# A change to a kernel

A Trainium2 kernel in Tile. Each change is traced through the code before it is run; then its result is given, and at the end why.

## The inputs

From the reference program:

~~~python
D_MODEL = 1024
BATCH = 1
SEQ = 512
DEPTH = 2
RET_HEADS = 4
RET_DK = 128
RET_DV = 128
FOX_HEADS = 8
FOX_DH = 64
D_FF = 2816
CHUNK = 128
Q_BLOCK = 128
ROPE_BASE = 10000.0
EPS = 1e-6
RET_QK = RET_HEADS * RET_DK
RET_V = RET_HEADS * RET_DV
FOX_W = FOX_HEADS * FOX_DH
IN_SPLITS = (RET_QK, RET_QK, RET_V, RET_V, FOX_W, FOX_W, FOX_W, FOX_HEADS, D_MODEL, D_MODEL)
IN_COLS = sum(IN_SPLITS)
kernel_name = "hybrid_retention_forgetting_attention_macaron"
_drawn_inputs = setup_inputs
def setup_inputs(seed: int = 0) -> dict:
    key = jax.random.key(seed)
    ks = jax.random.split(key, 16)
    f32 = jnp.float32
    def nrm(k, shape, fan_in):
        return jax.random.normal(k, shape, f32) * (fan_in ** -0.5)
    def gain(k, shape):
        return 1.0 + 0.02 * jax.random.normal(k, shape, f32)
    return {
        "x": jax.random.normal(ks[0], (BATCH, SEQ, D_MODEL), f32),
        "norm_ffn1": gain(ks[1], (DEPTH, D_MODEL)),
        "w_ffn1_in": nrm(ks[2], (DEPTH, D_MODEL, 2 * D_FF), D_MODEL),
        "w_ffn1_out": nrm(ks[3], (DEPTH, D_FF, D_MODEL), D_FF),
        "norm_mix": gain(ks[4], (DEPTH, D_MODEL)),
        "w_in": nrm(ks[5], (DEPTH, D_MODEL, IN_COLS), D_MODEL),
        "b_forget": jax.random.uniform(ks[6], (DEPTH, FOX_HEADS), f32, minval=1.0, maxval=4.0),
        "ret_norm": gain(ks[7], (DEPTH, RET_V)),
        "w_o_ret": nrm(ks[8], (DEPTH, RET_V, D_MODEL), RET_V),
        "w_o_fox": nrm(ks[9], (DEPTH, FOX_W, D_MODEL), FOX_W),
        "w_out": nrm(ks[10], (DEPTH, D_MODEL, D_MODEL), D_MODEL),
        "norm_ffn2": gain(ks[11], (DEPTH, D_MODEL)),
        "w_ffn2_in": nrm(ks[12], (DEPTH, D_MODEL, 2 * D_FF), D_MODEL),
        "w_ffn2_out": nrm(ks[13], (DEPTH, D_FF, D_MODEL), D_FF),
        "norm_final": gain(ks[14], (D_MODEL,)),
    }
def setup_inputs(seed=0):
    import zlib
    import numpy as np
    out = dict(_drawn_inputs(seed))
    spreads = {}
    factors = {'norm_ffn1': 3.833,
     'norm_mix': 2.747,
     'ret_norm': 6.456,
     'norm_ffn2': 5.226,
     'norm_final': 2.872}
    for name, (base, spread) in spreads.items():
        noise = np.random.default_rng([zlib.crc32(name.encode()), seed]).standard_normal(out[name].shape)
        drawn = base * np.exp(spread * noise) if base else spread * noise
        out[name] = __import__('jax').numpy.asarray(drawn.astype(out[name].dtype))
    for name, factor in factors.items():
        out[name] = (out[name] * factor).astype(out[name].dtype)
    return out
~~~

## The kernel

This version passes the check below. Parts that the changes do not touch are left out, as marked.

~~~python
from contextlib import ExitStack
import concourse.bass as bass
from concourse import mybir
from concourse._compat import with_exitstack
F32 = mybir.dt.float32
FR = mybir.dt.float32r
AF = mybir.ActivationFunctionType
ALU = mybir.AluOpType
AX = mybir.AxisListType
PSUM = bass.MemoryType.PSUM
DRAM = bass.MemoryType.DRAM
P = 128
T = 512
D = 1024
KD = D // P
TB = T // P
DEPTH = 2
DFF = 2816
NFF = DFF // P
FF_PARTS = (((0, 4), (4, 4)), ((8, 4), (12, 4)), ((16, 2), (18, 4)))
FF_FIRST = (((2, 4),), ((6, 4), (10, 4)), ((14, 4), (18, 4)))
FF_PAIRED = (((0, 4), (4, 2)), ((6, 4), (10, 4)), ((14, 4), (18, 4)))
RH = 4
FH = 8
FD = 64
EPS = 1e-6
NEG = -1e30
C_RQ, C_RK, C_RV, C_RG = 0, 512, 1024, 1536
C_FQ, C_FK, C_FV, C_FF = 2048, 2560, 3072, 3584
C_GR, C_GF = 3592, 4616
SLOTS = {
    "x": 8, "g": 6, "r": 3, "a": 8, "p": 3, "t": 5,
}
PAIRS = {"xh": 8, "v": 4, "o": 4, "y": 4, "qk": 4}
WB = 3
@with_exitstack
def trunk(
    ctx: ExitStack,
    tc,
    x,
    norm_ffn1,
    w_ffn1_in,
    w_ffn1_out,
    norm_mix,
    w_in,
    b_forget,
    ret_norm,
    w_o_ret,
    w_o_fox,
    w_out,
    norm_ffn2,
    w_ffn2_in,
# ... lines 53 to 60 left out
):
    nc = tc.nc
    V, S, G, PE = nc.vector, nc.scalar, nc.gpsimd, nc.tensor
    const = ctx.enter_context(tc.tile_pool(name="const", bufs=1))
    wp = ctx.enter_context(tc.tile_pool(name="wp", bufs=1))
    sp = ctx.enter_context(tc.tile_pool(name="sp", bufs=1))
    tp = ctx.enter_context(tc.tile_pool(name="tp", bufs=2))
    dp = ctx.enter_context(tc.tile_pool(name="dp", bufs=2, space=DRAM))
    ps = ctx.enter_context(tc.tile_pool(name="ps", bufs=1, space=PSUM))
    def st(tag, name, dt=F32):
        return sp.tile([P, T], dt, tag=tag, bufs=SLOTS[tag], name=name)
    def st2(tag, name, dt=FR):
        return sp.tile([P, 2 * T], dt, tag=tag, bufs=PAIRS[tag], name=name)
    def hl(tag, name):
        t = st2(tag, name)
        return t[:, 0:T], t[:, T:2 * T]
    def wide(name, dt=F32):
        return sp.tile([P, 10 * P], dt, tag="wide", bufs=3, name=name)
    def small(shape, name, dt=F32, bufs=2):
        return tp.tile(shape, dt, tag=name, bufs=bufs, name=name)
    def pst(tag, bufs, name):
        return ps.tile([P, T], F32, tag=tag, bufs=bufs, name=name)
    def acc(name, other=False):
        return pst("lg", 2, name) if other else pst("acc", 3, name)
    def load(dst, src):
        nc.sync.dma_start(dst, src)
    ident = const.tile([P, P], F32, name="ident")
    load(ident, c_ident)
    NV = 6 * KD + DEPTH * 4
    gcol = const.tile([P, P], F32, name="gcol")
    ncol = const.tile([P, P], F32, name="ncol")
    ones = const.tile([P, 1], F32, name="ones")
    G.memset(ones, 1.0)
    mhalf = const.tile([P, TB], F32, name="mhalf")
    G.memset(mhalf, -0.5)
    mask = const.tile([P, P], F32, name="mask")
    def gain(n, l, m):
        c = (n * DEPTH + l) * KD + m
        return gcol[:, c:c + 1]
    def ngain(n, l, m):
        c = (n * DEPTH + l) * KD + m
        return ncol[:, c:c + 1]
    def rgain(l, h):
        c = 6 * KD + l * 4 + h
        return gcol[:, c:c + 1]
    def gains(a, b, parts):
        gvec = st("t", "gvec")[:, 0:P]
        G.memset(gvec, 0.0)
        for r, v in parts:
            v = v.rearrange("l (m p) -> (l m) p", p=P)
            load(gvec[r:r + v.shape[0]], v)
        o = pst("pt", 2, "gT")
        PE.transpose(o[:, 0:P], gvec, ident)
        V.tensor_copy(gcol[:, a:b], o[:, a:b])
        V.tensor_scalar(
            out=ncol[:, a:b], in0=o[:, a:b], scalar1=-1.0, scalar2=None, op0=ALU.mult
        )
    def rest_of_constants():
        gains(DEPTH * KD, NV, (
            (DEPTH * KD, norm_mix), (2 * DEPTH * KD, norm_ffn2), (6 * KD, ret_norm),
        ))
        load(mask, c_mask)
    xs = [st("x", f"x{m}") for m in range(KD)]
    xH, xL = [None] * KD, [None] * KD
    sqa = [None, None]
    def split(src, hi, lo, lo_eng=None):
        S.copy(hi, src)
        (lo_eng or V).tensor_tensor(out=lo, in0=src, in1=hi.bitcast(F32), op=ALU.subtract)
    def rows(w, r0, r1, c0, c1):
        return w[r0:r1, c0:c1].rearrange("(k p) c -> p k c", p=P)
    def halves(nm, dims, idx):
        n = dims[0] * dims[1]
        res = []
        for i, a in enumerate(idx):
            h = wp.tile([P, 1024], FR, tag="wH", bufs=WB, name=f"wH_{nm}{i}")
            lo = wp.tile([P, 1024], FR, tag="wL", bufs=WB, name=f"wL_{nm}{i}")
            h3, l3 = (
                x[:, 0:n].rearrange("p (k c) -> p k c", k=dims[0]) for x in (h, lo)
            )
            split(a, h3, l3)
            res.append((h3, l3))
        return res
    def staged(nm, parts, nk, nc_):
        w = wp.tile([P, 2048], F32, tag="wst", bufs=2, name=f"wst_{nm}")
        w = w[:, 0:nk * nc_].rearrange("p (k c) -> p k c", k=nk)
        for ks, cs, src in parts:
            load(w[:, ks, cs], src)
        return w
    ALL = slice(None)
    last_mm = [None]
    def pair(nm, parts, nk=KD):
        w = staged(nm, parts, nk, 2 * P)
        return halves(nm, (nk, P), [w[:, :, j * P:(j + 1) * P] for j in range(2)])
    def cols2(w, c, r0=0, r1=D):
        return [(ALL, ALL, rows(w, r0, r1, c, c + 2 * P))]
    def mm3(o, wh, wl, mh, ml, first, last):
        PE.matmul(o, wh, mh, start=first, stop=False)
        PE.matmul(o, wh, ml, start=False, stop=False)
        PE.matmul(o, wl, mh, start=False, stop=last)
    def proj(o, w, mvH, mvL, k0=0, nk=KD, first=True, last=True):
        h, lo = w
        for k in range(nk):
            mm3(
                o, h[:, k0 + k], lo[:, k0 + k], mvH[k], mvL[k],
                first and k == 0, last and k == nk - 1,
            )
    def proj_tok(o, b, w, k0, nk, last_k, mvH, mvL):
        h, lo = w
        bs = slice(b * P, (b + 1) * P)
        for k in range(nk):
            kk = k0 + k
            PE.matmul(o, mvH[kk][:, bs], h[:, k], start=kk == 0, stop=False)
            PE.matmul(o, mvH[kk][:, bs], lo[:, k], start=False, stop=False)
            last_mm[0] = PE.matmul(
                o, mvL[kk][:, bs], h[:, k], start=False, stop=kk == last_k
            ).ins
    def square(src, i):
        sq = st("r" if i < 2 else "t", "sq")
        S.activation(sq, src, AF.Square)
        if i < 2:
            sqa[i] = sq
        else:
            G.dma_start(sqa[i % 2], sq, accum_op=ALU.add)
        if i == KD - 1:
            V.tensor_tensor(out=sqa[0], in0=sqa[0], in1=sqa[1], op=ALU.add)
    def prep(n, l, m):
        g = gain(n, l, m)
        src = xs[m]
        xH[m], xL[m] = hl("xh", f"xh{m}")
        S.activation(xH[m], src, AF.Copy, scale=g)
        V.scalar_tensor_tensor(
            out=xL[m], in0=src, scalar=g, in1=xH[m].bitcast(F32),
            op0=ALU.mult, op1=ALU.subtract,
        )
        square(src, m)
    forms = {}
    FORM_TAGS = ("y",) * 2 + ("xh",) * 8 + ("o",) * 4
    FIRST_TAGS = ("y",) * 2 + ("o",) * 4 + ("v",) * 4 + ("qk",) * 4
    tags = [None]
    def scaled(h, lo, src, g):
        S.activation(h, src, AF.Copy, scale=g)
        V.scalar_tensor_tensor(
            out=lo, in0=src, scalar=g, in1=h.bitcast(F32), op0=ALU.mult, op1=ALU.subtract
        )
    def prep_forms(n, l, k):
        prep_blocks(n, l, k)
        prep_sums(n, l, k)
        square(xs[k], 2 * k)
        square(xs[k + 4], 2 * k + 1)
    def prep_blocks(n, l, k, first=False):
        if k == 0:
            tags[0] = iter(FIRST_TAGS if first else FORM_TAGS)
            forms.clear()
        x1, x2 = xs[k], xs[k + 4]
        H2 = T // 2
        b2 = st2(next(tags[0]), f"b2_{k}")
        scaled(b2[:, 0:T], b2[:, T:2 * T], x2, gain(n, l, k + 4))
        if k % 2 == 0:
            forms["n1", k // 2] = st2(next(tags[0]), f"n1_{k}")
        n1 = forms["n1", k // 2][:, (k % 2) * T:(k % 2 + 1) * T]
        scaled(n1[:, 0:H2], n1[:, H2:T], x1[:, 0:H2], ngain(n, l, k))
        for q in range(2):
            def at(t, c):
                return t[:, c + q * P:c + (q + 1) * P]
            forms["b21", k, q] = at(b2, 0), at(b2, T)
            forms["b22", k, q] = at(b2, H2), at(b2, T + H2)
            forms["n11", k, q] = at(n1, 0), at(n1, H2)
    def prep_sums(n, l, k):
        x1, x2 = xs[k], xs[k + 4]
        H2 = T // 2
        b1 = st("t", "b1")
        S.activation(b1, x1, AF.Copy, scale=gain(n, l, k))
        mt = wide("mt")[:, 0:2 * T]
        m1, m2, m3, m4 = (mt[:, i * H2:(i + 1) * H2] for i in range(4))
        V.tensor_tensor(out=m1, in0=b1[:, 0:H2], in1=b1[:, H2:T], op=ALU.subtract)
        V.scalar_tensor_tensor(
            out=m2, in0=x2[:, H2:T], scalar=gain(n, l, k + 4), in1=m1, op0=ALU.mult, op1=ALU.add
        )
        V.scalar_tensor_tensor(
            out=m3, in0=x2[:, H2:T], scalar=ngain(n, l, k + 4), in1=b1[:, H2:T],
            op0=ALU.mult, op1=ALU.add,
        )
        V.scalar_tensor_tensor(
            out=m4, in0=x2[:, 0:H2], scalar=gain(n, l, k + 4), in1=m2,
            op0=ALU.mult, op1=ALU.subtract,
        )
        mh, ml = st2(next(tags[0]), f"mh{k}"), st2(next(tags[0]), f"ml{k}")
        split(mt, mh, ml)
        for q in range(2):
            def at(t, c):
                return t[:, c + q * P:c + (q + 1) * P]
            for i in range(4):
                forms[f"m{i + 1}", k, q] = at(mh, i * H2), at(ml, i * H2)
    def to_dram(cols, n, nm):
        o = pst("pt", 2, f"{nm}T")
        PE.transpose(o[0:n, 0:P], cols, ident)
        sb = small([P, P], "rowsT")
        V.tensor_copy(sb[0:n], o[0:n, 0:P])
        d = dp.tile([n, P], F32, tag=f"d{n}", name=f"{nm}_d")
        load(d, sb[0:n])
        return d
    def bcast(row, tag, nm):
        t = st(tag, nm)
        load(t, row.to_broadcast([P, T]))
        return t
    def flat(d):
        return d.rearrange("(o b) t -> o (b t)", o=1)
    def rstd(src, count, nm, tag="pt", bufs=2):
        o = pst(tag, bufs, f"{nm}s")
        for b in range(TB):
            PE.matmul(o[:, b:b + 1], src[:, b * P:(b + 1) * P], ones, start=True, stop=True)
        return rpow(o[:, 0:TB], count, nm)
    def rpow(sums, count, nm):
        n = sums.shape[1]
        ms, r = small([P, n], f"ms{nm}"), small([P, n], f"rs{nm}")
        V.tensor_scalar(
            out=ms, in0=sums, scalar1=1.0 / count, scalar2=EPS, op0=ALU.mult, op1=ALU.add
        )
        G.tensor_tensor(out=r, in0=ms, in1=mhalf[:, 0:n], op=ALU.pow)
        return r
    def stats():
        rtok = rstd(sqa[0], D, "x")
        return rtok, bcast(flat(to_dram(rtok, TB, "r")), "r", "R")
    U_TAGS = ("g",) * 3 + ("p",) + ("a",) * 4
    places = {}
    def new_places(tags):
        places.update(zip(("A12", "A11", "S1", "S3", "A22", "free"), ("wst", "wst") + tags))
    def next_places():
        p = dict(places)
        places.update({
            "A12": p["free"], "A11": p["S1"], "S1": p["S3"], "S3": p["A11"], "A22": p["A12"],
            "free": p["A22"],
        })
    def wtile(w, i):
        tag = w if i % 4 else "y"
        pool, bufs = (wp, WB) if i % 4 else (sp, PAIRS["y"])
        return pool.tile([P, 1024], FR, tag=tag, bufs=bufs, name=f"{w}_{i}")
    ring = [0]
    def ffn_group(w, f, n, todo, rtok, aside):
        cw = n * P
        nk = 1024 // cw
        nh = 4 // nk
        ca, cb = f * P, DFF + f * P
        def v3(t):
            return t.rearrange("p (k c) -> p k c", k=nk)
        def place(nm, tag=None):
            tag = tag or places[nm]
            nm = f"{nm}_{f}"
            if tag == "wst":
                t = wp.tile([P, 2048], F32, tag="wst", bufs=2, name=f"wst_{nm}")
                return [t[:, s * 1024:(s + 1) * 1024] for s in range(nh)]
            if tag == "a":
                return [st("a", f"{nm}_{s}") for s in range(2 * nh)]
            return [st2(tag, f"{nm}_{s}", F32) for s in range(nh)]
        def piece(ts, r, c, s):
            n = 4 // len(ts)
            return (
                ts[s].rearrange("p (k c) -> p k c", k=n),
                rows(w, r + s * n * P, r + (s + 1) * n * P, c, c + cw),
            )
        def plain(ts, r, c):
            for s, t in enumerate(ts):
                load(*piece(ts, r, c, s))
            return ts
        def summed(ts, r0, c0, r1, c1):
            for s, t in enumerate(ts):
                load(*piece(ts, r0, c0, s))
                G.dma_start(*piece(ts, r1, c1, s), accum_op=ALU.add)
            return ts
        K2 = 4 * P
        raw = {}
        raw["A12"] = plain(place("A12"), K2, ca)
        raw["A11"] = plain(place("A11"), 0, ca)
        raw["S1"] = summed(place("S1", aside), 0, cb, K2, cb)
        raw["S3"] = summed(place("S3", aside), 0, ca, 0, cb)
        raw["A22"] = plain(place("A22"), K2, cb)
        next_places()
        def weights(nm):
            res = []
            for s in range(nh):
                h, lo = wtile("wH", ring[0]), wtile("wL", ring[0])
                ring[0] += 1
                ts = raw[nm]
                n = len(ts) // nh
                for i in range(n):
                    c = slice(i * 1024 // n, (i + 1) * 1024 // n)
                    split(ts[s * n + i], h[:, c], lo[:, c])
                res.append((v3(h), v3(lo)))
            return res
        def mm(*args, **kw):
            last_mm[0] = PE.matmul(*args, skip_group_check=True, **kw).ins
        def step(nm, form, banks, first):
            wh = weights(nm)
            for q in range(2):
                o = banks[q][:, 0:cw]
                for k in range(4):
                    h, lo = (x[:, k % nk] for x in wh[k // nk])
                    sh, sl = forms[form, k, q]
                    mm(o, sh, h, start=first and k == 0, stop=False)
                    mm(o, sh, lo, start=False, stop=False)
                    mm(o, sl, h, start=False, stop=k == 3)
        def more(nm, by, out):
            n = max(len(raw[nm]), len(raw[by]))
            def bit(ts, s):
                m = n // len(ts)
                z = ts[0].shape[1] // m
                return ts[s // m][:, s % m * z:(s % m + 1) * z]
            for s in range(n):
                V.tensor_tensor(
                    out=bit(raw[out], s), in0=bit(raw[nm], s), in1=bit(raw[by], s), op=ALU.add
                )
            raw[nm + by] = raw[out]
        def halves_of(t):
            return [t[:, q * T:q * T + cw] for q in range(2)]
        Y = [acc("Y0"), pst("po", 1, "Y1")]
        step("A12", "b21", Y, True)
        X = [acc("X0"), acc("X1")]
        step("A11", "n11", X, True)
        for go in todo[0:1]:
            go()
        c1 = halves_of(wide("c1"))
        for q in range(2):
            S.copy(c1[q], X[q][:, 0:cw])
            V.tensor_tensor(out=c1[q], in0=Y[q][:, 0:cw], in1=c1[q], op=ALU.subtract)
        more("S1", "A11", "A11")
        step("S1A11", "m2", X, False)
        for go in todo[1:]:
            go()
        d = halves_of(wide("d"))
        for q in range(2):
            S.copy(d[q], X[q][:, 0:cw])
        with tc.issue_after(last_mm[0]):
            r = rtok()
        W = [acc("W0", True), acc("W1", True)]
        step("S1", "m1", W, True)
        for q in range(2):
            S.activation(c1[q], c1[q], AF.Silu, scale=r[:, q:q + 1])
        step("S3", "m3", X, False)
        e = [st("t", f"e{q}")[:, 0:cw] for q in range(2)]
        for q in range(2):
            S.copy(e[q], X[q][:, 0:cw])
            V.tensor_tensor(out=e[q], in0=e[q], in1=W[q][:, 0:cw], op=ALU.subtract)
        more("S1A11", "A12", "A12")
        step("S1A11A12", "b22", W, False)
        for q in range(2):
            V.tensor_tensor(out=d[q], in0=W[q][:, 0:cw], in1=d[q], op=ALU.subtract)
            S.activation(d[q], d[q], AF.Silu, scale=r[:, 2 + q:3 + q])
            V.scalar_tensor_tensor(
                out=d[q], in0=e[q], scalar=r[:, 2 + q:3 + q], in1=d[q],
                op0=ALU.mult, op1=ALU.mult,
            )
        step("A22", "m4", X, False)
        for q in range(2):
            V.scalar_tensor_tensor(
                out=c1[q], in0=X[q][:, 0:cw], scalar=r[:, q:q + 1], in1=c1[q],
                op0=ALU.mult, op1=ALU.mult,
            )
        return [c1[0], c1[1], d[0], d[1]]
    def turned(ub, j, u):
        o = pst("pt", 2, "uT")
        for b in range(TB):
            PE.transpose(o[:, b * P:(b + 1) * P], ub[b][:, j * P:(j + 1) * P], ident)
        tag = U_TAGS[len(u)]
        h, lo = st(tag, "uH", FR), st(tag, "uL", FR)
        split(o, h, lo)
        u.append((h, lo))
    def ffn_in(rtok, w, groups, aside, u):
        todo = []
        ring[0] = 0
        for i, (f, n) in enumerate(groups):
            ub = ffn_group(w, f, n, todo, rtok, aside if i == 0 else None)
            todo = [
                lambda ub=ub, js=js: [turned(ub, j, u) for j in js]
                for js in (range(0, n // 2), range(n // 2, n))
            ]
        return todo
    def ffn_plain(w, mk):
        u, sil = [], []
        cha = mk(w, 0)
        chb = mk(w, DFF, True)
        for k in range(4):
            prep_blocks(0, 0, k, True)
        for k in range(2):
            prep_sums(0, 0, k)
        rtok = rpow(sums(), D, "x")
        R = bcast(flat(to_dram(rtok, TB, "r")), "r", "R")
        for jj in range(2):
            o = acc("pa")
            proj(o, cha[jj], xH, xL)
            t = st("t", "t1")
            V.tensor_tensor(out=t, in0=o, in1=R, op=ALU.mult)
            s = st("p", "sil")
            S.activation(s, t, AF.Silu)
            sil.append(s)
        for jj in range(2):
            o = acc("pb", True)
            proj(o, chb[jj], xH, xL)
            t = st("t", "t2")
            V.tensor_tensor(out=t, in0=o, in1=R, op=ALU.mult)
            V.tensor_tensor(out=t, in0=t, in1=sil[jj], op=ALU.mult)
            h, lo = st(U_TAGS[jj], "uH", FR), st(U_TAGS[jj], "uL", FR)
            split(t, h, lo)
            u.append((h, lo))
        for k in range(2, 4):
            prep_sums(0, 0, k)
        return u, rtok
    def lazy(make):
        got = []
        def get():
            if not got:
                got.append(make())
            return got[0]
        return get
    def ffn(l, which, w_i, w_o, done, paired, first=None):
        rtok = lazy(lambda: rstd(sqa[0], D, "x"))
        parts = FF_FIRST if first else FF_PAIRED if paired else FF_PARTS
        new_places(("xh",) * 4 if first else ("v", "v", "qk", "qk"))
        for pi, groups in enumerate(parts):
            last = pi == len(parts) - 1
            u = []
            if first and pi == 0:
                u, rt = ffn_plain(w_i[l], first)
                rtok = lambda: rt
            todo = ffn_in(
                rtok, w_i[l], groups, "a" if pi == 0 and (first or which == 2) else None, u
            )
            if first and pi == 0:
                rest_of_constants()
            f1 = groups[-1][0] + groups[-1][1]
            f0 = 0 if pi == 0 else groups[0][0]
            nf = f1 - f0
            n0 = nf - groups[-1][1]
            for mi in range(KD // 2):
                ms = (mi, mi + 4) if last and paired else (2 * mi, 2 * mi + 1)
                os_ = [acc("po", mi % 2 == 1) for _ in range(2)]
                r0 = f0 * P
                wt = staged(f"o{which}{l}_{f0}_{mi}", [], nf, 2 * P)
                if ms[1] == ms[0] + 1:
                    load(wt, rows(w_o[l], r0, r0 + nf * P, ms[0] * P, (ms[1] + 1) * P))
                else:
                    for jj in range(2):
                        c = slice(jj * P, (jj + 1) * P)
                        load(wt[:, :, c], rows(w_o[l], r0, r0 + nf * P, ms[jj] * P, (ms[jj] + 1) * P))
                for k0, k1 in ((0, n0), (n0, nf)):
                    nk = k1 - k0
                    h, lo = (
                        wp.tile([P, 1024], FR, tag=t, bufs=WB, name=f"{t}_o")[:, 0:nk * 2 * P]
                        .rearrange("p (k c) -> p k c", k=nk) for t in ("wH", "wL")
                    )
                    split(wt[:, k0:k1], h, lo)
                    if mi == 0:
                        for go in todo[0 if k0 == 0 else 1:1 if k0 == 0 else 2]:
                            go()
                    for jj in range(2):
                        c = slice(jj * P, (jj + 1) * P)
                        if mi == 0 and k0:
                            assert len(u) == nf
                        proj(
                            os_[jj], (h[:, :, c], lo[:, :, c]),
                            [x[0] for x in u[k0:k1]], [x[1] for x in u[k0:k1]],
                            nk=nk, first=k0 == 0, last=k1 == nf,
                        )
                for jj in range(2):
                    m = ms[jj]
                    V.scalar_tensor_tensor(
                        out=xs[m], in0=os_[jj], scalar=0.5, in1=xs[m],
                        op0=ALU.mult, op1=ALU.add,
                    )
                    if last and not paired:
                        done(m)
                if last and paired:
                    done(mi)
    def ffn_last(l, w_i, w_o):
        rtok = lazy(lambda: rstd(sqa[0], D, "x"))
        new_places(("v", "v", "qk", "qk"))
        xt = [[None, None] for _ in range(TB)]
        gf = []
        def turn():
            for n in range(2):
                for b in range(TB):
                    xt[b][n] = st("x" if n else "r" if b < 3 else "p", f"xt{b}{n}")
                    o = pst("pt", 2, "xtp")
                    for m in range(4):
                        PE.transpose(
                            o[:, m * P:(m + 1) * P], xs[n * 4 + m][:, b * P:(b + 1) * P], ident
                        )
                    S.copy(xt[b][n], o)
            for n in range(2):
                g = st("x", f"gf{n}")
                load(
                    g, norm_final[n * T:(n + 1) * T].rearrange("(o d) -> o d", o=1).to_broadcast([P, T])
                )
                gf.append(g)
        def add(b, n, o, c0=0, c1=T):
            xv = xt[b][n][:, c0:c1]
            V.scalar_tensor_tensor(
                out=xv, in0=o, scalar=0.5, in1=xv, op0=ALU.mult, op1=ALU.add
            )
            return xv
        ss = [small([P, 4], f"ss{b}", bufs=1) for b in range(TB)]
        def added(b, n, o, c0=0, c1=T, col=0):
            xv = add(b, n, o[:, 0:c1 - c0], c0, c1)
            sq = st("a", "sqf")
            S.activation(sq[:, c0:c1], xv, AF.Square, accum_out=ss[b][:, col:col + 1])
            eng = G if b < TB - 1 else V
            eng.tensor_tensor(out=xv, in0=xv, in1=gf[n][:, c0:c1], op=ALU.mult)
        def finish(b, cols):
            s1 = small([P, 1], "s1")
            V.tensor_reduce(out=s1, in_=ss[b][:, 0:cols], op=ALU.add, axis=AX.X)
            r1 = rpow(s1, D, "f")
            for n in range(2):
                if n == 0:
                    S.activation(xt[b][n], xt[b][n], AF.Copy, scale=r1)
                else:
                    V.tensor_scalar(
                        out=xt[b][n], in0=xt[b][n], scalar1=r1, scalar2=None, op0=ALU.mult
                    )
                load(out[0, b * P:(b + 1) * P, n * T:(n + 1) * T], xt[b][n])
# ... lines 579 to 593 left out
        for pi, groups in enumerate(FF_PARTS):
            last = pi == len(FF_PARTS) - 1
            u = []
            todo = ffn_in(rtok, w_i[l], groups, None if pi else "a", u)
            f0, nf = groups[0][0], sum(n for _, n in groups)
            def product(o, b, unit, c0=0, c1=T):
                k, h, lo = unit
                bs = slice(b * P, (b + 1) * P)
                for i in range(2):
                    uh, ul = (x[:, bs] for x in u[k + i])
                    hh, ll = h[:, i, c0:c1], lo[:, i, c0:c1]
                    PE.matmul(o, uh, hh, start=k + i == 0, stop=False)
                    PE.matmul(o, uh, ll, start=False, stop=False)
                    PE.matmul(o, ul, hh, start=False, stop=k + i == nf - 1)
            if pi == 0:
                turn()
            for n in range(2):
                if last and n == 1:
                    break
                os_ = [acc(f"po{b}", b % 2 == n) for b in range(TB)]
                for unit in units(f0, nf, n):
                    if todo:
                        todo.pop(0)()
                    for b in range(TB):
                        product(os_[b], b, unit)
                for b in range(TB):
                    if last:
                        added(b, 0, os_[b])
                    else:
                        add(b, n, os_[b])
        kept = list(units(f0, nf, 1))
        os_ = [acc(f"pz{b}", b % 2 == 1) for b in range(2)]
        for unit in kept:
            for b in range(2):
                product(os_[b], b, unit)
        for b in range(2):
            added(b, 1, os_[b], col=1)
            finish(b, 2)
        for b in range(2, TB):
            cs = ((0, T),) if b < TB - 1 else ((0, T // 2), (T // 2, T))
            for i, (c0, c1) in enumerate(cs):
                o = acc(f"pz{b}{i}", (b + i) % 2 == 1)
                for unit in kept:
                    product(o[:, 0:c1 - c0], b, unit, c0, c1)
                added(b, 1, o, c0, c1, col=1 + i)
            finish(b, 1 + len(cs))
    def mix(l):
        w = w_in[l]
        def vproj(c0, nm):
            vH, vL = [], []
            os_ = []
            def part(q):
                if q == 0:
                    os_.extend(acc(f"pv{b}", b == TB - 1) for b in range(TB))
                r0 = q * T
                n = f"{nm}{l}{q}"
                wt = staged(n, [(ALL, ALL, rows(w, r0, r0 + T, c0, c0 + T))], 4, T)
                for i, wh in enumerate(halves(n, (2, T), [wt[:, 0:2], wt[:, 2:4]])):
                    for b in range(TB):
                        proj_tok(os_[b], b, wh, q * 4 + 2 * i, 2, KD - 1, xH, xL)
                if q == 1:
                    for b in range(TB):
                        h, lo = hl("v", "v")
                        S.activation(h, os_[b], AF.Copy, scale=rtok[:, b:b + 1])
                        V.scalar_tensor_tensor(
                            out=lo, in0=os_[b], scalar=rtok[:, b:b + 1], in1=h.bitcast(F32),
                            op0=ALU.mult, op1=ALU.subtract,
                        )
                        vH.append(h)
# ... lines 663 to 666 left out
        cd = dp.tile([FH, T], F32, tag="dc", name="c_d")
        def forget():
# ... lines 669 to 680 left out
            for k in range(KD):
                wk = ws[k // 4][:, k % 4]
                PE.matmul(of, wk, xH[k], start=k == 0, stop=False)
                PE.matmul(of, wk, xL[k], start=False, stop=k == KD - 1)
            z = st("t", "z")[0:FH]
            V.tensor_copy(z, of[32:32 + FH])
            V.tensor_tensor(out=z, in0=of[0:FH], in1=z, op=ALU.add)
            V.tensor_tensor(out=z, in0=z, in1=R[0:FH], op=ALU.mult)
            V.tensor_scalar(out=z, in0=z, scalar1=bf, scalar2=None, op0=ALU.add)
            lz = st("t", "lz")[0:FH]
            V.scalar_tensor_tensor(out=lz, in0=z, scalar=-1.0, in1=z, op0=ALU.mult, op1=ALU.min)
            S.activation(lz, lz, AF.Exp)
            S.activation(lz, lz, AF.Ln, bias=1.0)
            V.scalar_tensor_tensor(out=z, in0=z, scalar=0.0, in1=lz, op0=ALU.min, op1=ALU.subtract)
            one = st("a", "one")[0:FH]
            G.memset(one, 1.0)
            V.tensor_tensor_scan(lz, one, z, 0.0, ALU.mult, ALU.subtract)
            load(cd, lz)
        oH, oL = [None] * 4, [None] * 4
        qs, ks = {}, {}
        def fqk(p):
            got = []
            def fq():
# ... lines 704 to 708 left out
                o = acc("pq")
                proj(o, got[0], xH, xL)
                q = st("t", "qt")
                V.scalar_tensor_tensor(
                    out=q, in0=o, scalar=FD ** -0.5, in1=R, op0=ALU.mult, op1=ALU.mult
                )
                qp = hl("qk", "q")
                for hh in range(2):
                    qq = qp[hh]
                    a, b = slice(hh * 64, hh * 64 + 64), slice(64 - hh * 64, 128 - hh * 64)
                    S.copy(qq[a], q[a])
                    G.tensor_tensor(out=qq[b], in0=q[a], in1=qq[a].bitcast(F32), op=ALU.subtract)
                    qs[2 * p + hh] = qq
            def fk():
                o = acc("pk")
                proj(o, got[1], xH, xL)
                for hh in range(2):
                    a = slice(hh * 64, hh * 64 + 64)
                    kd = st("t", f"kd{hh}")
                    for b in (slice(0, 64), slice(64, 128)):
                        V.tensor_tensor(out=kd[b], in0=o[a], in1=R[a], op=ALU.mult)
                    k1, k2 = hl("qk", f"k{hh}")
                    split(kd, k1, k2, G)
                    ks[2 * p + hh] = (k1, k2)
# ... lines 733 to 735 left out
        def probs(h, i):
            if i == 0:
                neg, diag = bcast(cd[h:h + 1], "a", f"neg{h}"), st("a", f"diag{h}")
                G.tensor_tensor(
                    out=diag.rearrange("p (b t) -> p b t", b=TB),
                    in0=neg.rearrange("p (b t) -> p b t", b=TB),
                    in1=mask.unsqueeze(1).to_broadcast([P, TB, P]), op=ALU.add,
                )
                soft[h] = (wide(f"pr{h}"), neg, diag)
# ... lines 745 to 792 left out
        def gated(o, tag, nm):
            t = st(tag, nm)
            V.tensor_tensor(out=t, in0=o, in1=R, op=ALU.mult)
            return t
        def gate(gi, m0):
            got = []
            def one(jj):
                if jj == 0:
                    c0 = (C_GR, C_GF)[gi]
                    got.extend(pair(f"g{l}{gi}{m0}", cols2(w, c0 + m0 * P)))
                o = acc("pg")
                proj(o, got[jj], xH, xL)
                gates[gi, m0 + jj] = gated(o, "g", "gt")
            return [lambda: one(0), lambda: one(1)]
# ... lines 807 to 810 left out
        def rqk(h):
            got = []
            def one(n):
# ... lines 814 to 819 left out
                CR, SR = rot
# ... lines 821 to 826 left out
                o = acc("prq")
                proj(o, got[n], xH, xL)
                a, bb = st("t", "ra"), st("t", "rb")
                V.tensor_tensor(out=a, in0=o, in1=CR, op=ALU.mult)
                V.tensor_tensor(out=bb[0:64], in0=o[64:128], in1=SR[64:128], op=ALU.mult)
                V.tensor_tensor(out=bb[64:128], in0=o[0:64], in1=SR[0:64], op=ALU.mult)
                G.tensor_tensor(out=a, in0=a, in1=bb, op=ALU.add)
                hi, lo = hl("qk", "rq")
                split(a, hi, lo, G)
                rqks[h, n] = (hi, lo)
            return [lambda: one(0), lambda: one(1)]
        def rgate(h0):
            got = []
            def one(jj):
                if jj == 0:
                    got.extend(pair(f"rg{l}{h0}", cols2(w, C_RG + h0 * P)))
                o = acc("prg")
                proj(o, got[jj], xH, xL)
                sgs[h0 + jj] = gated(o, "g", "sg")
            return [lambda: one(0), lambda: one(1)]
        decs = {}
        def retain(h):
            env = {}
            def score(j):
# ... lines 851 to 859 left out
                sc = pst("lg", 2, "sc")
                mm3(sc[:, :n], kH[:, js], kL[:, js], qH[:, j * P:], qL[:, j * P:], True, True)
                s = st("a", "s")
                V.tensor_tensor(out=s[:, :n], in0=sc[:, :n], in1=decs[h][:, :n], op=ALU.mult)
# ... lines 864 to 870 left out
            def post():
# ... lines 872 to 881 left out
                G.tensor_tensor(out=osb, in0=osb, in1=sg, op=ALU.mult)
                yH[h], yL[h] = hl("y", "y")
                split(osb, yH[h], yL[h], G)
            return [lambda j=j: score(j) for j in range(TB)] + [post]
        def interleave(main, fill):
            done = 0
            for i, f in enumerate(main):
                f()
                upto = (i + 1) * len(fill) // len(main)
                while done < upto:
                    fill[done]()
                    done += 1
        def step(h):
            res = []
            for i in range(TB):
                if h < FH:
                    res.append(lambda i=i: probs(h, i))
                if h > 0:
                    res.append(lambda i=i: weigh(h - 1, i))
            return res
        rv_units[0]()
        with tc.issue_after(last_mm[0]):
            rtok = rstd(sqa[0], D, "x")
            R = bcast(flat(to_dram(rtok, TB, "r")), "r", "R")
# ... lines 906 to 912 left out
        for f in fqk(0):
            f()
        interleave(step(0) + step(1), fqk(1))
        interleave(step(2) + step(3), fqk(2) + gate(0, 0))
        interleave(step(4) + step(5), fqk(3) + gate(1, 0))
        interleave(step(6) + step(7) + step(8), gate(0, 2))
        mH, mL = [], []
        def m_pair(m):
            return hl("v" if m < 4 else "qk", f"m{m}")
        for m in range(0, KD, 2):
            for gi in range(2):
# ... lines 924 to 931 left out
            for jj in range(2):
                g0, g1 = gates[0, m + jj], gates[1, m + jj]
                with tc.issue_after(last_exp[0]):
                    S.activation(g0, g0, AF.Sigmoid)
                    S.activation(g1, g1, AF.Sigmoid)
                o2 = acc("pyr", True)
                proj(o2, ch[jj], yH, yL, nk=4)
                V.tensor_tensor(out=g0, in0=o2, in1=g0, op=ALU.mult)
                o1 = acc("pyf", True)
                proj(o1, ch[jj], oH, oL, k0=4, nk=4)
                V.tensor_tensor(out=g1, in0=o1, in1=g1, op=ALU.mult)
                G.tensor_tensor(out=g0, in0=g0, in1=g1, op=ALU.add)
                hi, lo = m_pair(m + jj)
                split(g0, hi, lo, G)
                mH.append(hi)
                mL.append(lo)
        for k in range(KD // 2):
# ... lines 949 to 953 left out
            for jj in range(2):
                m = k + 4 * jj
                o = acc("pw", k % 2 == 1)
                proj(o, ch[jj], mH, mL)
                V.tensor_tensor(out=xs[m], in0=o, in1=xs[m], op=ALU.add)
            prep_forms(2, l, k)
    ssx = const.tile([P, 2 * TB], F32, name="ssx")
    def sums():
        o = small([P, TB], "sumx")
        V.tensor_tensor(out=o, in0=ssx[:, 0:TB], in1=ssx[:, TB:2 * TB], op=ALU.add)
        return o
    def first_pair(w, c0, aside=False):
        n = 2 if aside else 4
        if aside:
            ts = [st("a", "w0").rearrange("p (k c) -> p k c", k=n) for _ in range(4)]
        else:
            t = wp.tile([P, 2048], F32, tag="wst", bufs=2, name="wst_first")
# ... lines 971 to 975 left out
        for jj in range(2):
            res.append([
                wp.tile([P, 1024], FR, tag=tag, bufs=WB, name=f"{tag}_first")
                .rearrange("p (k c) -> p k c", k=KD) for tag in ("wH", "wL")
            ])
        for jj in range(2):
# ... lines 982 to 986 left out
        return res
    def inputs():
        for hf in range(2):
            xi = []
            for b in range(TB):
                t = st("g", "xi")
                load(t, x[0, b * P:(b + 1) * P, hf * T:(hf + 1) * T])
                xi.append(t)
            if hf == 0:
                gains(0, DEPTH * KD, ((0, norm_ffn1),))
            for m in range(hf * 4, hf * 4 + 4):
                o = pst("pt", 2, "xT") if m % 2 else pst("lg", 2, "xT")
                for b in range(TB):
                    PE.transpose(o[:, b * P:(b + 1) * P], xi[b][:, (m % 4) * P:(m % 4 + 1) * P], ident)
                if m % 2:
                    S.copy(xs[m], o)
                else:
                    V.tensor_copy(xs[m], o)
                xH[m], xL[m] = hl("xh", f"xh{m}")
                scaled(xH[m], xL[m], xs[m], gain(0, 0, m))
            for b in range(TB):
                sq = st("r", "sq")
                c = hf * TB + b
                S.activation(sq, xi[b], AF.Square, accum_out=ssx[:, c:c + 1])
    inputs()
    for l in range(DEPTH):
        ffn(l, 1, w_ffn1_in, w_ffn1_out, lambda m: prep(1, l, m), False, None if l else first_pair)
        mix(l)
        if l + 1 < DEPTH:
            ffn(l, 2, w_ffn2_in, w_ffn2_out, lambda k: prep_forms(0, l + 1, k), True)
        else:
            ffn_last(l, w_ffn2_in, w_ffn2_out)
def _tables():
    import numpy as np
    f = np.float32
    half = P // 2
    inv = np.power(f(10000.0), -np.arange(0, P, 2, dtype=f) / f(P)).astype(f)
# ... lines 1024 to 1038 left out
_INS = [
# ... lines 1040 to 1042 left out
_CONSTS = ["c_cos", "c_sin", "c_decay", "c_mask", "c_ident"]
def kernel(**inputs):
# ... lines 1045 to 1048 left out
    nc = bacc.Bacc(
        "TRN2", target_bir_lowering=False, num_devices=1, dynamic_dma_scratch_size=2048
    )
    tables = _tables()
    arrays, args = {}, []
    for name in _INS + _CONSTS:
        a = np.ascontiguousarray(inputs[name] if name in inputs else tables[name])
        arrays[f"in_{name}"] = a
        args.append(
            nc.dram_tensor(f"in_{name}", a.shape, mybir.dt.from_np(a.dtype), kind="ExternalInput").ap()
        )
    o = nc.dram_tensor("out_0", (1, T, D), F32, kind="ExternalOutput").ap()
    with tile.TileContext(nc, schedule_with_timeline_sim=True) as tc:
        trunk(tc, *args, o)
    r = run_bass_kernel_spmd(nc, [arrays], core_ids=[0])
    return r.results[0]["out_0"]
~~~

## The check

Each version is built for the chip and then run in the instruction-level simulator with its race detector on. The run must end, and the outputs must be finite and agree with the reference within bounds. A version can fail by a data race, a semaphore race, a deadlock, NaN or inf, wrong values, a read of memory that it has not written, or a refusal by the build. The simulator fills memory that was never written with NaN and refuses most reads of bytes that still belong to an earlier tile. Tile gives a tile its slot at its first write; tiles of one tag take their slots in the order in which the code first writes them, while other ready work may be reordered; a deadlock over slots is found when the kernel is built.

## Change 1, to the kernel above

~~~diff
--- before.py
+++ after.py
@@ -195,7 +195,7 @@
         square(src, m)
     forms = {}
     FORM_TAGS = ("y",) * 2 + ("xh",) * 8 + ("o",) * 4
-    FIRST_TAGS = ("y",) * 2 + ("o",) * 4 + ("v",) * 4 + ("qk",) * 4
+    FIRST_TAGS = ("o",) * 4 + ("v",) * 4
     tags = [None]
     def scaled(h, lo, src, g):
         S.activation(h, src, AF.Copy, scale=g)
@@ -207,24 +207,28 @@
         prep_sums(n, l, k)
         square(xs[k], 2 * k)
         square(xs[k + 4], 2 * k + 1)
-    def prep_blocks(n, l, k, first=False):
+    def blocks(k, b1, b2):
+        H2 = T // 2
+        for q in range(2):
+            for nm, b, c in (("b11", b1, 0), ("b21", b2, 0), ("b22", b2, H2)):
+                forms[nm, k, q] = tuple(t[:, c + q * P:c + (q + 1) * P] for t in b)
+    def first_blocks():
+        tags[0] = iter(FIRST_TAGS)
+        for k in range(4):
+            blocks(k, (xH[k], xL[k]), (xH[k + 4], xL[k + 4]))
+    def prep_blocks(n, l, k):
         if k == 0:
-            tags[0] = iter(FIRST_TAGS if first else FORM_TAGS)
+            tags[0] = iter(FORM_TAGS)
             forms.clear()
         x1, x2 = xs[k], xs[k + 4]
         H2 = T // 2
         b2 = st2(next(tags[0]), f"b2_{k}")
         scaled(b2[:, 0:T], b2[:, T:2 * T], x2, gain(n, l, k + 4))
         if k % 2 == 0:
-            forms["n1", k // 2] = st2(next(tags[0]), f"n1_{k}")
-        n1 = forms["n1", k // 2][:, (k % 2) * T:(k % 2 + 1) * T]
-        scaled(n1[:, 0:H2], n1[:, H2:T], x1[:, 0:H2], ngain(n, l, k))
-        for q in range(2):
-            def at(t, c):
-                return t[:, c + q * P:c + (q + 1) * P]
-            forms["b21", k, q] = at(b2, 0), at(b2, T)
-            forms["b22", k, q] = at(b2, H2), at(b2, T + H2)
-            forms["n11", k, q] = at(n1, 0), at(n1, H2)
+            forms["b1", k // 2] = st2(next(tags[0]), f"b1_{k}")
+        b1 = forms["b1", k // 2][:, (k % 2) * T:(k % 2 + 1) * T]
+        scaled(b1[:, 0:H2], b1[:, H2:T], x1[:, 0:H2], gain(n, l, k))
+        blocks(k, (b1[:, 0:H2], b1[:, H2:T]), (b2[:, 0:T], b2[:, T:2 * T]))
     def prep_sums(n, l, k):
         x1, x2 = xs[k], xs[k + 4]
         H2 = T // 2
@@ -233,17 +237,14 @@
         mt = wide("mt")[:, 0:2 * T]
         m1, m2, m3, m4 = (mt[:, i * H2:(i + 1) * H2] for i in range(4))
         V.tensor_tensor(out=m1, in0=b1[:, 0:H2], in1=b1[:, H2:T], op=ALU.subtract)
-        V.scalar_tensor_tensor(
-            out=m2, in0=x2[:, H2:T], scalar=gain(n, l, k + 4), in1=m1, op0=ALU.mult, op1=ALU.add
-        )
-        V.scalar_tensor_tensor(
-            out=m3, in0=x2[:, H2:T], scalar=ngain(n, l, k + 4), in1=b1[:, H2:T],
-            op0=ALU.mult, op1=ALU.add,
-        )
-        V.scalar_tensor_tensor(
-            out=m4, in0=x2[:, 0:H2], scalar=gain(n, l, k + 4), in1=m2,
-            op0=ALU.mult, op1=ALU.subtract,
-        )
+        for o, a, g, b in (
+            (m2, x2[:, H2:T], ngain(n, l, k + 4), m1),
+            (m3, x2[:, H2:T], gain(n, l, k + 4), b1[:, H2:T]),
+            (m4, x2[:, 0:H2], ngain(n, l, k + 4), m2),
+        ):
+            V.scalar_tensor_tensor(
+                out=o, in0=a, scalar=g, in1=b, op0=ALU.mult, op1=ALU.subtract
+            )
         mh, ml = st2(next(tags[0]), f"mh{k}"), st2(next(tags[0]), f"ml{k}")
         split(mt, mh, ml)
         for q in range(2):
@@ -375,13 +376,13 @@
         Y = [acc("Y0"), pst("po", 1, "Y1")]
         step("A12", "b21", Y, True)
         X = [acc("X0"), acc("X1")]
-        step("A11", "n11", X, True)
+        step("A11", "b11", X, True)
         for go in todo[0:1]:
             go()
         c1 = halves_of(wide("c1"))
         for q in range(2):
             S.copy(c1[q], X[q][:, 0:cw])
-            V.tensor_tensor(out=c1[q], in0=Y[q][:, 0:cw], in1=c1[q], op=ALU.subtract)
+            V.tensor_tensor(out=c1[q], in0=Y[q][:, 0:cw], in1=c1[q], op=ALU.add)
         more("S1", "A11", "A11")
         step("S1A11", "m2", X, False)
         for go in todo[1:]:
@@ -399,11 +400,11 @@
         e = [st("t", f"e{q}")[:, 0:cw] for q in range(2)]
         for q in range(2):
             S.copy(e[q], X[q][:, 0:cw])
-            V.tensor_tensor(out=e[q], in0=e[q], in1=W[q][:, 0:cw], op=ALU.subtract)
+            V.tensor_tensor(out=e[q], in0=e[q], in1=W[q][:, 0:cw], op=ALU.add)
         more("S1A11", "A12", "A12")
         step("S1A11A12", "b22", W, False)
         for q in range(2):
-            V.tensor_tensor(out=d[q], in0=W[q][:, 0:cw], in1=d[q], op=ALU.subtract)
+            V.tensor_tensor(out=d[q], in0=W[q][:, 0:cw], in1=d[q], op=ALU.add)
             S.activation(d[q], d[q], AF.Silu, scale=r[:, 2 + q:3 + q])
             V.scalar_tensor_tensor(
                 out=d[q], in0=e[q], scalar=r[:, 2 + q:3 + q], in1=d[q],
@@ -438,8 +439,7 @@
         u, sil = [], []
         cha = mk(w, 0)
         chb = mk(w, DFF, True)
-        for k in range(4):
-            prep_blocks(0, 0, k, True)
+        first_blocks()
         for k in range(2):
             prep_sums(0, 0, k)
         rtok = rpow(sums(), D, "x")
@@ -457,7 +457,9 @@
             proj(o, chb[jj], xH, xL)
             t = st("t", "t2")
             V.tensor_tensor(out=t, in0=o, in1=R, op=ALU.mult)
-            V.tensor_tensor(out=t, in0=t, in1=sil[jj], op=ALU.mult)
+            V.scalar_tensor_tensor(
+                out=t, in0=t, scalar=-1.0, in1=sil[jj], op0=ALU.mult, op1=ALU.mult
+            )
             h, lo = st(U_TAGS[jj], "uH", FR), st(U_TAGS[jj], "uL", FR)
             split(t, h, lo)
             u.append((h, lo))
@@ -474,7 +476,7 @@
     def ffn(l, which, w_i, w_o, done, paired, first=None):
         rtok = lazy(lambda: rstd(sqa[0], D, "x"))
         parts = FF_FIRST if first else FF_PAIRED if paired else FF_PARTS
-        new_places(("xh",) * 4 if first else ("v", "v", "qk", "qk"))
+        new_places(("qk",) * 4 if first else ("v", "v", "qk", "qk"))
         for pi, groups in enumerate(parts):
             last = pi == len(parts) - 1
             u = []
@@ -523,7 +525,7 @@
                 for jj in range(2):
                     m = ms[jj]
                     V.scalar_tensor_tensor(
-                        out=xs[m], in0=os_[jj], scalar=0.5, in1=xs[m],
+                        out=xs[m], in0=os_[jj], scalar=-0.5, in1=xs[m],
                         op0=ALU.mult, op1=ALU.add,
                     )
                     if last and not paired:
@@ -554,7 +556,7 @@
         def add(b, n, o, c0=0, c1=T):
             xv = xt[b][n][:, c0:c1]
             V.scalar_tensor_tensor(
-                out=xv, in0=o, scalar=0.5, in1=xv, op0=ALU.mult, op1=ALU.add
+                out=xv, in0=o, scalar=-0.5, in1=xv, op0=ALU.mult, op1=ALU.add
             )
             return xv
         ss = [small([P, 4], f"ss{b}", bufs=1) for b in range(TB)]
~~~

### Trace

1. Hunks in order.
 - `FIRST_TAGS` shrinks from 14 pair tags to 8: four "o", four "v".
 - `blocks` and `first_blocks` are new: `forms` b11, b21, b22 point into `xH`/`xL` (tag "xh") for the first FFN. `prep_blocks` stores +gain under "b1" in place of the -gain n1.
 - `prep_sums`: m2, m3, m4 take new scalars, and the second op is subtract throughout.
 - `ffn_group`: the A11 step reads "b11"; c1, e and d become sums in place of differences.
 - `ffn_plain`: calls `first_blocks()`; t gets a factor -1.
 - `ffn`: `new_places` for the first FFN goes from "xh"×4 to "qk"×4; the residual factor is -0.5.
 - `ffn_last.add`: factor -0.5.

2. Algebra of the forms. Let B11, B12 be the token halves of scaled x1, and B21, B22 those of x2. Now m1 = B11-B12. m2 = -B22-m1 = -(B22-B12+B11). m3 = B22-B12. m4 = -B21-m2 = B22-B12+B11-B21. The old m2, m3, m4 were the exact negatives, and so was n11 against b11. m1, b21 and b22 keep their sign.

3. Banks. X collects A11·b11, S1A11·m2, S3·m3 and A22·m4, so every product in X is negated at every stage. Y (A12·b21) and W (S1·m1, then b22) are unchanged. Old c1 = Y-X and new c1 = Y+X give the same value. Old d = W-d and new d = W+d, where d copies X, also agree. So both Silu inputs keep their sign. Old e = X-W, new e = X+W = -(old e). The final X is negated too. All four returned blocks are therefore negated, with the gates correct.

4. Does every consumer absorb the minus? `turned` splits the blocks into u. `ffn_plain` multiplies by `scalar=-1.0` with `in1=sil[jj]`, so u[0] and u[1] are negated as well. `ffn` uses -0.5 and `add` uses -0.5; `added` goes through `add`. Squares come from xv after the add. Signs are consistent in all three FFN paths.

5. Form names. `step` is called with b21, b11, m2, m1, m3, b22, m4. `blocks` writes the three b names for k 0..3 and q 0..1, and `prep_sums` writes m1..m4 by `f"m{i + 1}"`. In `first_blocks`, `t[:, c + q * P:...]` with c = 256 and q = 1 ends at 512 of a T-wide half. For `prep_blocks`, b1 is sliced at c = 0 only, ending at 256, its width. Everything is written by `scaled` in `inputs()` or `prep_blocks` before being read.

6. Tag iterator. The first FFN draws two tags per `prep_sums` call: k=0 and k=1 take o,o,o,o; k=2 and k=3 take v,v,v,v. Eight draws from eight entries. The later path draws 4 b2, 2 b1 and 8 m tiles = 14 from `FORM_TAGS`, which has 14. Both iterators suffice.

7. Are the "xh" tiles alive for the first FFN? Eight tiles from `inputs()` fill `"xh": 8`. The next "xh" tiles come from `prep(1, l, m)` through `done(m)` in the last part, after all `ffn_in` groups have been issued. m=0's new tile needs xh0 released; its last reader is a step of the group at f=18, which does not need `done`. No cycle there. No place tile takes "xh" any more.

8. New operands. The -1.0 multiply reads SBUF t and sil on Vector. c1, d and e each read one PSUM operand and one SBUF operand, which respects the Trainium skill's PSUM rule of at most one PSUM tensor input for a Vector instruction. Legal.

9. Place tiles in "qk". Does every group fit in `"qk": 4`? For n=4: cw=512, nk=1024//512=2, nh=4//2=2. `place` returns two tiles for tag "qk", each [P, 1024] F32, so each place costs two slots.
 The start is A12=wst, A11=wst, S1=qk, S3=qk, A22=qk, free=qk.
 Group f=2 (part 0) passes aside "a" for S1 and S3, so only A22 uses qk: 2 tiles. It runs to its end; A22 is released after `step("A22", "m4", X, False)`.

10. Rotation by `next_places`: A12 gets free=qk, A11 gets S1=qk, S1 gets S3=qk, S3 gets A11=wst, A22 gets A12=wst, free gets A22=qk. The next group is f=6 (part 1). `aside` is None there, because `pi == 0` is false. First writes in qk come in code order: A12_6_0, A12_6_1, A11_6_0, A11_6_1, S1_6_0, S1_6_1. That is six tiles for four slots.

11. Can two of the first four be released before S1 is loaded?
 - A12: read by `step("A12", "b21", Y, True)`, but later by `more("S1A11", "A12", "A12")`, which reads and rewrites it, and then by `step("S1A11A12", "b22", W, False)`.
 - A11: read by `step("A11", "b11", X, True)`, then by `more("S1", "A11", "A11")`, which rewrites it as S1A11; it is read again by the m2 step and the later `more`.
 In `more("S1","A11","A11")`, s=0 reads S1_6_0 and A11_6_0. S1_6_0's first write is the `load` in `summed`, which needs a qk slot. Those slots hold A12_6_0, A12_6_1, A11_6_0 and A11_6_1. The last access of each lies after an addition that reads the matching S1 piece: A11_6_0 and A12_6_0 need S1_6_0, the second pieces need S1_6_1.

12. Could a release per piece open a slot? With s=0 alone, the later `more` for piece 0 still reads S1_6_0 through S1A11. With s=1, piece 1 needs S1_6_1, whose first write follows S1_6_0's in the tag. No release comes first. The wait is closed: the S1 load waits for a slot, the slot waits for a `more`, and the `more` waits for the S1 load.

13. Comparison with counts that pass. The former "xh"×4 gave eight slots against these six tiles. The pattern ("v","v","qk","qk") at its second group puts A12 in qk (2), A11 and S1 in v (4), which fits four slots each. The edited first FFN alone exceeds the count.

14. Earlier trouble? `FIRST_TAGS` no longer takes qk, and the mixer's q/k pairs come after the FFN, so nothing else enlarges or relieves the tag before f=6. The parts left out of `first_pair` concern wst, "a" and wH/wL and add no qk slots.

15. Weighing. The sign rewrite closes, and so do the form names and the longer life of "xh". The slot cycle in "qk" at group f=6 holds on every schedule, since A12_6_0, A12_6_1, A11_6_0 and A11_6_1 hold all four slots and none can be released before S1_6_0 has one, and it is met while slots are assigned at build time. The forecast is a deadlock over the slots of tag "qk".

Verdict before the run: it deadlocks (chance of passing: 4 in 100).

### Result

The version deadlocked.

~~~text
DeadlockException: Deadlock detected!
Tile S1_6_0_980 (needed by I-982, InstDMACopy from kernel.py::86) is waiting for a slot of tag 'qk' of pool 'sp' (bufs=4); all of that tag's slots are held by A11_6_0_976, A11_6_1_977, A12_6_0_972, A12_6_1_973.
Tile wst_S1_10_1260 (needed by I-1261, InstDMACopy from kernel.py::86) is waiting for a slot of tag 'wst' of pool 'wp' (bufs=2); all of that tag's slots are held by wst_A22_6_991, wst_S3_6_986.
If the tiles on a line above must be live at the same time, raise bufs= for their tag or give some of them another tag.
  line 1063, in kernel: with tile.TileContext(nc, schedule_with_timeline_sim=True) as tc:
~~~

## Trying a fix

Steps 9 to 12 found this fault: at f=6 A12, A11 and S1 want six "qk" slots; A12_6_0, A12_6_1, A11_6_0 and A11_6_1 hold all four, and S1_6_0 waits. The `wst` line, S1_10 behind A22_6 and S3_6, follows from it. The repair must supply four more pair slots, which "y" has once `wtile` leaves it.

~~~diff
--- before.py
+++ after.py
@@ -294,6 +294,6 @@
         })
     def wtile(w, i):
-        tag = w if i % 4 else "y"
-        pool, bufs = (wp, WB) if i % 4 else (sp, PAIRS["y"])
+        tag = w if i % 4 or "y" in places.values() else "y"
+        pool, bufs = (wp, WB) if tag == w else (sp, PAIRS["y"])
         return pool.tile([P, 1024], FR, tag=tag, bufs=bufs, name=f"{w}_{i}")
     ring = [0]
@@ -477,5 +477,5 @@
         rtok = lazy(lambda: rstd(sqa[0], D, "x"))
         parts = FF_FIRST if first else FF_PAIRED if paired else FF_PARTS
-        new_places(("qk",) * 4 if first else ("v", "v", "qk", "qk"))
+        new_places(("qk", "qk", "y", "y") if first else ("v", "v", "qk", "qk"))
         for pi, groups in enumerate(parts):
             last = pi == len(parts) - 1
~~~

At f=6 A12 takes two "y" slots and A11 with S1 four "qk" slots. The rotation repeats its tags every three groups, and no tag ever serves more than two places of one group, so four slots each suffice. The new risk is `wtile` living on three `wH` and three `wL` slots; a step keeps only two of each, and older ones are freed by earlier matmuls. The shortened `FIRST_TAGS` leaves "y" free. Left-out lines keep some doubt. Chance of passing: 88 in 100.

The patched version passed the check.

The run confirms that the slot deadlock is gone with the sign rewrite kept; the patched version was not run on a chip. The patch cures the fault. It gives up the all-"qk" placement and, in the first FFN, the extra "y" buffers of `wtile`, so less weight splitting can run ahead. "must supply four more pair slots" is too strong: at f=6 six tiles face four slots, so at most two are missing. A larger "qk" count in `PAIRS` is another place, its space untested.

## Why change 1 failed

The rule comes from the code and the message: a tag's tiles that must be live together cannot exceed its bufs. Before the change the first FFN's places rotated over `"xh": 8`. Its forms had copies of their own, so the "xh" pairs were free after the plain projections, and those eight slots held the six tiles.

On a chip. The build stops while the instructions are being ordered, so no program exists and nothing reaches a chip.

The trace in hindsight. The forecast of the trace was right, and steps 9 to 12 decided it.

Step 5 is false in "Everything is written by `scaled`": m1 to m4 are written by `split(mt, mh, ml)` in `prep_sums`. Step 12 is false in "still reads S1_6_0 through S1A11": `raw[nm + by] = raw[out]` makes S1A11 the A11 tiles, so the later `more` reads A11_6_0. The cycle stands without it.

Step 14 rests on left-out lines of `first_pair`; the deadlock settled that doubt for "qk" only. The patched version then ran the sign rewrite of steps 2 to 4 and the "xh" lifetimes of step 7, and both passed the check.

To carry over. When rotating weight buffers are moved to another tag, run the rotation through each group and count tiles per matrix times the matrices live together on that tag against its bufs. The second group, where the aside no longer applies, was the first tight one here.
